# A change to a kernel

A Trainium2 kernel in raw Bass. Each change is traced through the code before it is run; then its result is given, and at the end why.

## The inputs

From the reference program:

~~~python
D_MODEL = 1024
BATCH = 1
SEQ = 256
DEPTH = 2
CHUNK = 64
N_MIXERS = 2
N_ATTN_LAYERS = (DEPTH + 1) // 2
N_REC_LAYERS = DEPTH // 2
N_HEADS = 16
HEAD_DIM = D_MODEL // N_HEADS
LEFT_CHUNKS = 8
BAND_CHUNKS = LEFT_CHUNKS + 1
BAND = BAND_CHUNKS * CHUNK
MAX_REL_DIST = 128
N_REL = 2 * MAX_REL_DIST + 1
NEG_INF = -1e30
D_RNN = D_MODEL
N_RG_BLOCKS = 8
RG_BLOCK = D_RNN // N_RG_BLOCKS
CONV_WIDTH = 4
RG_C = 8.0
D_FF = 4 * D_MODEL
RMS_EPS = 1e-6
DEPTH_2 = 1
N_MEM = 256
EPS = 1e-6
GLA_HEADS = 4
GLA_DK = D_MODEL // (2 * GLA_HEADS)
GLA_DV = D_MODEL // GLA_HEADS
GLA_RANK = 16
GLA_GATE_NORM = 16.0
GLA_CHUNK = 64
DSA_HEADS = 8
DSA_KV_HEADS = 2
DSA_HD = D_MODEL // DSA_HEADS
IDX_HEADS = 8
IDX_DIM = 64
TOPK_MAX = 256
Q_BLOCK = 128
REL_BUCKETS = 32
REL_MAX_DIST = 128
X_HEADS = 4
X_HD = D_MODEL // X_HEADS
N_BRANCH = 3
W_IN_COLS = 11352
_drawn_inputs = setup_inputs
def setup_inputs(seed=0):
    out = dict(first_inputs(seed))
    for name, value in second_inputs(seed + 1).items():
        if name != "x":
            out[name + "_2"] = value
    return out
def setup_inputs(seed=0):
    import zlib
    import numpy as np
    out = dict(_drawn_inputs(seed))
    spreads = {}
    factors = {'rec_b_ga': 21.372,
     'rec_b_gx': 5.686,
     'g_mem_2': 8.0,
     'b_gla_a_2': 8.0,
     'g_gla_2': 8.0,
     'rel_bias_2': 6.223}
    for name, (base, spread) in spreads.items():
        noise = np.random.default_rng([zlib.crc32(name.encode()), seed]).standard_normal(out[name].shape)
        drawn = base * np.exp(spread * noise) if base else spread * noise
        out[name] = __import__('jax').numpy.asarray(drawn.astype(out[name].dtype))
    for name, factor in factors.items():
        out[name] = (out[name] * factor).astype(out[name].dtype)
    return out
~~~

## The kernel

This version passes the check below. Parts that the changes do not touch are left out, as marked.

~~~python
from contextlib import ExitStack
from math import log
import numpy as np
import concourse.bass as bass
from concourse import mybir
P = 128
S = 256
D = 1024
NC = D // P
F32 = mybir.dt.float32
F32R = mybir.dt.float32r
ALU = mybir.AluOpType
ACT = mybir.ActivationFunctionType
AX = mybir.AxisListType.X
RAW, HIS, BT = 5, 3, 3
TILE = 2048
HALF = TILE // 2
# ... lines 18 to 33 left out
def plan():
# ... lines 35 to 42 left out
    out += [("dz", i) for i in range(4)] + [("dq", 3)] + [("xq", i) for i in range(4)] + [("gz", i) for i in range(4)]
    for i in range(4):
        out += [("ta", i), ("wd", i)]
    out += [("xz", i) for i in range(4)] + [("tg", 0), ("tg", 1)]
    out += [("wg", 0), ("wg", 1), ("tg", 2), ("tg", 3), ("wg", 2), ("wg", 3)]
    return out + [("tx", i) for i in range(4)] + [("wx", i) for i in range(4)] + [("wf", i) for i in range(4)]
PLAN = plan()
TILES = len(PLAN)
T_OF = {key: t for t, key in enumerate(PLAN)}
SPLITS = ["mix0", "mem", "mlp0", "mix1", "mlp1", "pre"]
TT = [(0, 256), (256, 384)]
CAUSAL = [(256, 0), (0, 128), (128, 256)]
CROSS = [(256, 0), (0, 128), (384, 256), (128, 384)]
# ... lines 56 to 62 stand in the diff
NST = {"gla": 0, "mlp0": 0, "mix1": 10, "mlp1": 20, "final": 30, "post": 50, "mix0": 60, "mem": 62}
class Side:
    def __init__(self, eng):
        self.eng, self.passed = eng, {}
    def wait_ge(self, sem, n):
        if n > self.passed.get(sem, 0):
            self.passed[sem] = n
            self.eng.wait_ge(sem, n)
def build(nc, A, out):
    ctx = ExitStack()
    def sem(name):
        return ctx.enter_context(nc.semaphore(name))
    raw_in = [sem(f"raw_in{i}") for i in range(RAW)]
    hi_cut, lo_cut, tile_used = sem("hi_cut"), sem("lo_cut"), sem("tile_used")
    first_hi, first_lo = sem("first_hi"), sem("first_lo")
    filled = [sem(f"filled{b}") for b in range(8)]
    freed = [sem(f"freed{b}") for b in range(8)]
    x_in = sem("x_in")
    ones_in, vec_in, ident_in, gmask_in, mem_in, h_in = (
        sem("ones_in"), sem("vec_in"), sem("ident_in"), sem("gmask_in"), sem("mem_in"), sem("h_in"))
    gatew_in, cm_in, out_done = sem("gatew_in"), sem("cm_in"), sem("out_done")
    bo_in, gf_in, gp_in, bo_added = sem("bo_in"), sem("gf_in"), sem("gp_in"), sem("bo_added")
# ... lines 85 to 90 stand in the diff
    h_added, ssq_made, ms_made, tok_rstd, hn_made = sem("h_added"), sem("ssq_made"), sem("ms_made"), sem("tok_rstd"), sem("hn_made")
    u_scaled, h_normed, bt_made = sem("u_scaled"), sem("h_normed"), sem("bt_made")
    sp_log, sp_made = sem("sp_log"), sem("sp_made")
    exp_made, p_made, o_high = sem("exp_made"), sem("p_made"), sem("o_high")
    z_made, z_high, z_low = sem("z_made"), sem("z_high"), sem("z_low")
    tap_made, xc_made, t_made = sem("tap_made"), sem("xc_made"), sem("t_made")
    gi_made, a_made, aa_made, mass_made, root_made, drive_made = (
        sem("gi_made"), sem("a_made"), sem("aa_made"), sem("mass_made"), sem("root_made"), sem("drive_made"))
    y_made, hs_gated, g_high, g_low = sem("y_made"), sem("hs_gated"), sem("g_high"), sem("g_low")
    score_read, mask_made, both_made = sem("score_read"), sem("mask_made"), sem("both_made")
    w_made, sum_made, ep_made, en_made, ex_made, kd_made = (
        sem("w_made"), sem("sum_made"), sem("ep_made"), sem("en_made"), sem("ex_made"), sem("kd_made"))
    d_high, d_low, silu_made = sem("d_high"), sem("d_low"), sem("silu_made")
    gsq_made, gms_made = sem("gsq_made"), sem("gms_made")
    merged_made, cross_min = sem("merged_made"), sem("cross_min")
    mv_high, mv_low, pt_high = sem("mv_high"), sem("mv_low"), sem("pt_high")
    mk_high, mk_low, xq_high, xq_low = sem("mk_high"), sem("mk_low"), sem("xq_high"), sem("xq_low")
    pair_made, pair_high, pair_low = sem("pair_made"), sem("pair_high"), sem("pair_low")
    zx_made, ox_gated, ox_high, ox_low = sem("zx_made"), sem("ox_gated"), sem("ox_high"), sem("ox_low")
    f_high, f_low, res_made = sem("f_high"), sem("f_low"), sem("res_made")
# ... lines 111 to 117 left out
    def place(name, off, free, dt=F32):
        return nc.alloc_sbuf_tensor_at(name, [P] + list(free), dt, offset=off)
    o_raw = region(RAW * 4 * TILE)
    o_hi = region(HIS * 4 * TILE)
    o_slot = [region(8192) for _ in range(15)]
    raw = [place(f"raw_{i}", o_raw + i * 8192, [TILE]) for i in range(RAW)]
    lo = [place(f"lo_{i}", o_raw + i * 8192, [TILE], F32R) for i in range(RAW)]
    hi = [place(f"hi_{i}", o_hi + i * 8192, [TILE], F32R) for i in range(HIS)]
    def slot(name, i, free=(NC, S), dt=F32, off=0):
        return place(name, o_slot[i] + off, free, dt)
    def small(name, free, dt=F32):
        n = 4
        for f in free:
            n *= f
        return place(name, region((n + 31) // 32 * 32), free, dt)
# ... lines 133 to 138 stand in the diff
    sq = [place(f"sq{i}", o_sq + 1024 * i, [S]) for i in range(4)]
    junk2 = place("junk2", o_tmp, [2, P])
    junk = [place(f"junk{i}", o_sq + 2048 * i, [512]) for i in range(2)]
    L = [small(f"L{i}", [512]) for i in range(2)]
    o_pt0 = top[0]
    PT = [small("PT0", [512])]
    o_pt1 = top[0]
    PT += [small("PT1", [512])]
    o_bt = region(BT * 1024)
    bt = [place(f"bt{i}", o_bt + 1024 * i, [S]) for i in range(BT)]
    stat = small("stat", [16, 8])
    nst = small("nst", [64])
    tmp = [place(f"tmp{i}", o_tmp + 1024 * i, [S]) for i in range(5)]
    epsc = small("epsc", [1])
    dec = small("dec", [2, 4, 4])
    sp_ = small("sp_", [24])
# ... lines 155 to 158 left out
    rms_t = slot("rms_t", 4, [S], off=6144)
    rstd = {"mix0": slot("rstd_x", 4, [S], off=4096), "mem": place("rstd_mem", o_pt1, [S])}
# ... lines 161 to 163 left out
    first, second_ = slot("first", 10, [3 * S + 16]), slot("second", 10, [2 * S], off=3584)
    gains = first[:, 3 * S:3 * S + NC]
    front = [slot("front1", 10, [5 * S], off=5632), slot("front2", 10, [5 * S], off=10752), slot("front3", 5, [5 * S])]
# ... lines 167 to 173 left out
    mk, mv = slot("mk", 3), slot("mv", 4, [2, D])
    bo = slot("bo", 6, [D], off=4096)
    zf = [slot(f"zf{i}", 5, [S], off=1024 * i) for i in range(4)]
    zr = [slot(f"zr{i}", 6, [S], off=1024 * i) for i in range(4)]
    zh = [slot(f"zh{i}", 7, [2, S], F32R, off=2048 * i) for i in range(3)]
    zl = [slot(f"zl{i}", 10, [2, S], F32R, off=2048 * i) for i in range(3)]
    hn = slot("hn", 8, [2, D])
    u, gF = slot("u", 9, [2, D]), slot("gF", 14, [D])
    XW = S + 3
    xbr = slot("xbr", 5, [NC, XW])
    xc, rg, ig, tt, yb = slot("xc", 7), slot("rg", 8), slot("ig", 9), slot("tt", 10), slot("yb", 11)
    gh, gl = slot("gh", 5, dt=F32R), slot("gl", 8, dt=F32R)
    sqs = [place("sqs", o_tmp, [4, S]), yb[:, 4:8, :]]
# ... lines 187 to 192 stand in the diff
    dq, iq = slot("dq", 6), slot("iq", 7, [4, S])
    dk, dv = slot("dk", 7, [2, S], off=4096), slot("dv", 7, [2, S], off=6144)
    sz = slot("sz", 8)
    T2 = slot("T2", 9, [8, 256])
    yh, yl = slot("yh", 10, dt=F32R), slot("yl", 11, dt=F32R)
    reset = slot("reset", 11, [S])
    gq, gk = slot("gq", 12, [4, S]), slot("gk", 12, [4, S], off=4096)
    gv = slot("gv", 13, [2, D])
    gb, kd = slot("gb", 14, [4, S]), slot("kd", 14, [4, S], off=4096)
    xq = slot("xq", 6)
    mkh, mkl = slot("mkh", 14, dt=F32R), slot("mkl", 3, dt=F32R)
    xqa, xqb, xql = place("xqa", o_tmp, [4, S], F32R), slot("xqb", 9, [4, S], F32R, off=4096), slot("xql", 6, dt=F32R)
    xqh = [(xqa, xqa, xqb, xqb)[n][:, 2 * (n % 2):2 * (n % 2) + 2, :] for n in range(4)]
# ... lines 206 to 209 left out
    at = [slot(f"at{i}", 9, [3, P], off=1536 * i) for i in range(2)]
# ... lines 211 to 217 left out
    bank = [ctx.enter_context(nc.psum_tensor(f"bank{i}", [P, 512], F32)) for i in range(8)]
# ... lines 219 to 222 left out
    full, free, bank_of, tile_end, bt_at = {}, {}, {}, {}, {}
# ... lines 224 to 229 left out
    def pe():
        PE = nc.tensor
        p = Side(PE)
        fills, reads = [0] * 8, [0] * 8
        tiles_n, read_by = [0], {}
        def fill(key, b, read=None):
            if b in read_by:
                p.wait_ge(*read_by.pop(b))
            p.wait_ge(freed[b], reads[b])
            fills[b] += 1
            full[key], bank_of[key] = (filled[b], fills[b]), bank[b]
            if key[0] in ROWS_ADDED:
                read_by[b] = (h_added, ROWS_ADDED[key[0]] + b + 1)
            elif read:
                read_by[b] = read
            else:
                reads[b] += 1
                free[key] = (freed[b], reads[b])
            return filled[b]
        def mm3(o, ah, al, bh, bl, start, stop):
            PE.matmul(o, ah, bh, start=start, stop=False)
            PE.matmul(o, ah, bl, start=False, stop=False)
            return PE.matmul(o, al, bh, start=False, stop=stop)
# ... lines 253 to 256 left out
        def feature(t, x, j, b, k_):
            wh, wl = hi[t % HIS], lo[t % RAW]
# ... lines 259 to 261 left out
            if k_ < NC - 1:
                PE.matmul(bank[b][:, :], wh[:, c:c + P], both_, start=k_ == 0, stop=False, skip_group_check=True)
                return PE.matmul(bank[b][:, 0:S], wl[:, c:c + P], x[:, k_, 0, :], start=False, stop=False, skip_group_check=True)
            PE.matmul(bank[b][:, 0:S], wl[:, c:c + P], x[:, k_, 0, :], start=False, stop=False, skip_group_check=True)
            return PE.matmul(bank[b][:, :], wh[:, c:c + P], both_, start=False, stop=True, skip_group_check=True)
        def plain(name, i, x, banks, within=()):
            t = T_OF[name, i]
            wh, wl = hi[t % HIS], lo[t % RAW]
            for j in range(2):
                done = fill((name, 2 * i + j), banks[j])
# ... lines 272 to 280 left out
        def half(name, i, j, x, b, ks=range(NC), last=False):
            t = T_OF[name, i]
            if ks[0] == 0:
                fill((name, 2 * i + j), b)
            wh, wl = hi[t % HIS], lo[t % RAW]
            def high(k_):
                p.wait_ge(hi_cut, cut_at(t, k_ // 4))
                c = k_ * 256 + j * 128
                return PE.matmul(bank[b][:, :], wh[:, c:c + P], x[:, k_, :, :].rearrange("p a b -> p (a b)"),
# ... lines 290 to 292 left out
            for k_ in ks:
                p.wait_ge(lo_cut, cut_at(t, k_ // 4))
                c = k_ * 256 + j * 128
                PE.matmul(bank[b][:, 0:S], wl[:, c:c + P], x[:, k_, 0, :], start=False, stop=False, skip_group_check=True)
# ... lines 297 to 304 left out
        def cols_as_ready(name, i, x, banks, split):
            t = T_OF[name, i]
            done = [fill((name, 2 * i + j), banks[j]) for j in range(2)]
# ... lines 308 to 314 left out
        def first_rows(t):
            for j in range(4 * t, 4 * t + 4):
# ... lines 317 to 319 left out
                for s_ in range(2):
                    b = 2 * c + s_
                    if kk == 0:
                        fill(("wv", b), b)
                    PE.matmul(bank[b][:, :], xh[:, kk, s_ * P:(s_ + 1) * P], hi[t][:, w], start=kk == 0, stop=False)
                p.wait_ge(x_low, low_at("mix0", kk))
                for s_ in range(2):
                    PE.matmul(bank[2 * c + s_][:, :], xl[:, kk, s_ * P:(s_ + 1) * P], hi[t][:, w], start=False, stop=False)
                p.wait_ge(first_lo, j + 1)
                for s_ in range(2):
                    r = slice(s_ * P, (s_ + 1) * P)
                    m = PE.matmul(bank[2 * c + s_][:, :], xh[:, kk, r], lo[t][:, w], start=False, stop=False)
            used(t, m)
        def value_rows(i):
            t = T_OF["wv", i]
            wh, wl = hi[t % HIS], lo[t % RAW]
            order = [(c, s_) for c in range(2) for s_ in range(2)]
            for k_ in range(2):
# ... lines 338 to 340 left out
                for c, s_ in order:
                    w, r = slice(k_ * D + c * 512, k_ * D + (c + 1) * 512), slice(s_ * P, (s_ + 1) * P)
                    PE.matmul(bank[2 * c + s_][:, :], xh[:, kk, r], wh[:, w], start=False, stop=False)
                    PE.matmul(bank[2 * c + s_][:, :], xl[:, kk, r], wh[:, w], start=False, stop=False)
                p.wait_ge(lo_cut, cut_at(t, k_))
                for c, s_ in order:
                    w, r = slice(k_ * D + c * 512, k_ * D + (c + 1) * 512), slice(s_ * P, (s_ + 1) * P)
                    m = PE.matmul(bank[2 * c + s_][:, :], xh[:, kk, r], wl[:, w], start=False, stop=kk == NC - 1)
# ... lines 349 to 354 left out
        def tokens(name, i, x, banks, ts=(0, 1)):
            t = T_OF[name, i]
            c, part = i // 2, i % 2
            wh, wl = hi[t % HIS], lo[t % RAW]
            for s_, k_ in [(s_, k_) for s_ in ts for k_ in range(4)]:
                b = banks[s_]
                if part == 0 and k_ == 0:
                    fill((name, c, s_), b)
                p.wait_ge(lo_cut, cut_at(t, k_ // 2))
                w, r = slice(k_ * 512, (k_ + 1) * 512), slice(s_ * P, (s_ + 1) * P)
                kk = 4 * part + k_
                m = mm3(bank[b][:, :], x[0][:, kk, r], x[1][:, kk, r], wh[:, w], wl[:, w],
                        part == 0 and k_ == 0, part == 1 and k_ == 3)
                if part and k_ == 3:
                    m.then_inc(filled[b], 1)
            if ts[-1] == 1:
                if part:
                    tile_end[t] = full[name, c, 1]
                else:
                    used(t, m)
        def rows(name, i, n, xh_, xl_, cs=(0, 1), ks=(0, 1), last=1):
            t = T_OF[name, i]
            wh, wl = hi[t % HIS], lo[t % RAW]
            order = [(c, s_) for c in cs for s_ in range(2)]
            for k_ in ks:
                p.wait_ge(lo_cut, cut_at(t, k_))
                for c, s_ in order:
                    b = 2 * c + s_
                    if i == 0 and k_ == 0:
                        fill((name, b), b)
# ... lines 385 to 392 left out
                used(t, m)
        def total(name, first):
            done = fill(("sum", name), 6)
            p.wait_ge(sq_added, first + 7)
            PE.matmul(bank[6][:, 0:S], ones[:, :], sq[3][:, :], start=True, stop=True).then_inc(done, 1)
        def scores(qT, kT, b, key):
            done = fill(key, b)
            PE.matmul(bank[b][:, 0:256], qT[:, P:S], kT, start=True, stop=True)
            PE.matmul(bank[b][:, 256:384], qT[:, 0:P], kT[:, 0:P], start=True, stop=True,
                      skip_group_check=True).then_inc(done, 1)
        def turn(n, blocks, b=5):
            p.wait_ge(p_made, n + 1)
            done = fill(("turn", n), b)
# ... lines 406 to 411 stand in the diff
            return PE.matmul(o[:, P:S], V[:, 1, a:b], PT[n % 2][:, 256:384], start=False, stop=True)
        def turned(name, src, c, ready, banks, read):
            p.wait_ge(*ready)
            for m_ in range(2):
                b = banks[m_]
                done = fill(("turned", name, 2 * c + m_), b, read[m_])
                for e in range(4):
                    j, s_ = 4 * c + 2 * m_ + e // 2, e % 2
                    m = PE.transpose(bank[b][:, e * P:(e + 1) * P], src[:, s_, j * P:(j + 1) * P], ident[:, :])
                m.then_inc(done, 1)
        def turned_x(name, src, ready, n0):
            for c in range(2):
                turned(name, src, c, (ready, n0 + 2 * c + 2), (2 * c, 2 * c + 1),
                       [(x_low, low_at(name, 4 * c + 1)), (x_low, low_at(name, 4 * c + 3))])
        X, M = (xh, xl), (mh, ml)
        p.wait_ge(warm_set, 1)
        for i in range(2):
            PE.matmul(bank[7][:, :], warm[:, 0:P], warm[:, :], start=True, stop=True)
# ... lines 430 to 440 left out
        def pair_scores(j):
# ... lines 442 to 444 left out
            done = [fill(("s", 2 * j + e), (4, 6)[e]) for e in range(2)]
            for a, b, n, c in ((P, S, S, 0), (0, P, P, 256)):
                for e in range(2):
                    r = slice(64 * e, 64 * e + 64)
                    m = PE.matmul(bank[(4, 6)[e]][:, c:c + n], q[r, j, a:b], k[r, j, 0:n], start=True, stop=True, skip_group_check=True)
                    if c:
                        m.then_inc(done[e], 1)
        def pair_av(j):
            for e in range(2):
                p.wait_ge(*free["turn", 2 * j + e])
            done = fill(("av", j), 7)
            for kb, c, e_ in ((0, 0, 256), (1, 256, 384)):
                for e in range(2):
                    n = 2 * j + e
                    m = PE.matmul(bank[7][64 * e:64 * e + 64, S - (e_ - c):S], v[:, kb, n * 64:n * 64 + 64], PT[e][:, c:e_],
# ... lines 460 to 465 left out
        for j in range(9):
# ... lines 467 to 475 left out
            if j:
                turn(2 * j - 2, CAUSAL)
            if j == 8:
                turn(15, CAUSAL, 4)
# ... lines 480 to 483 left out
            if 0 < j < 8:
                turn(2 * j - 1, CAUSAL)
# ... lines 486 to 508 left out
        def gates(n):
            p.wait_ge(xc_made, n + 1)
            p.wait_ge(gatew_in, 16)
            for m, b in ((0, 6 * (1 - n % 2)), (1, 7 - 6 * (n % 2))):
                done = fill(("gate", n, m), b)
                PE.matmul(bank[b][:, 0:S], gw[:, m, n, :], xc[:, n, :], start=True, stop=True).then_inc(done, 1)
# ... lines 515 to 519 left out
        plain("rin", 4, X, (4, 5), (6, 7))
        for i in range(5, 8):
            plain("rin", i, X, (2, 3) if i % 2 else (4, 5))
        for i in range(2):
            tokens("mv", i, M, (7, 6))
# ... lines 525 to 528 left out
        tokens("mv", 2, M, (7, 6))
        tokens("mv", 3, M, (7, 6), (0,))
        turned_x("pre", hn, hn_made, 4)
        tokens("mv", 3, M, (7, 6), (1,))
# ... lines 533 to 536 left out
        done = fill(("iw", 0), 1)
        for j in range(2):
            m = PE.transpose(bank[1][:, 32 * j:32 * j + 32], low[0:32, j * P:(j + 1) * P], ident[0:32, 0:32])
        m.then_inc(done, 1)
        def index_heads(first):
            for j in (first // 2, first // 2 + 1):
                p.wait_ge(*free["iq", j])
                done = [fill(("is", 2 * j + e), (6, 7, 2, 3)[2 * (j % 2) + e]) for e in range(2)]
                for a, b, n, c in ((P, S, S, 0), (0, P, P, 256)):
                    for e in range(2):
                        r = slice(64 * e, 64 * e + 64)
                        m = PE.matmul(bank_of["is", 2 * j + e][:, c:c + n], iq[r, j, a:b], ik[r, 0:n], start=True, stop=True, skip_group_check=True)
# ... lines 549 to 555 left out
        for j in range(2):
            done = fill(("dv", j), 4 + j)
            for k_ in range(NC):
                p.wait_ge(lo_cut, cut_at(t, k_ // 4))
                w, r = slice(k_ * 256, (k_ + 1) * 256), slice(j * P, (j + 1) * P)
                m = mm3(bank[4 + j][:, 0:S], xh[:, k_, r], xl[:, k_, r], hi[t % HIS][:, w], lo[t % RAW][:, w],
# ... lines 562 to 567 left out
            cols("gq", i, X2, (4, 5))
        def decay_sums():
            p.wait_ge(cm_in, 48)
            done = [fill(("ga", n), (6, 7, 0, 1)[n]) for n in range(4)]
            for n in range(4):
                r = slice(32 * n, 32 * n + 16)
                PE.matmul(bank[(6, 7, 0, 1)[n]][:, 0:S], up[r, :], low[r, :], start=True, stop=True).then_inc(done[n], 1)
        cols("gk", 0, X2, (4, 5))
        cols("gk", 1, X2, (0, 1))
        for i in range(4):
            tokens("gv", i, X, (4, 5) if i < 2 else (2, 3))
            if i == 0:
                decay_sums()
# ... lines 581 to 587 stand in the diff
                else:
                    half(name, a, b, X2, (6, 3)[b])
            if i < 8:
# ... lines 591 to 607 stand in the diff
            p.wait_ge(kd_made, n + 1)
            done = fill(("gat", n), 0)
            for j in range(2):
                m = PE.matmul(bank[0][:, j * P:(j + 1) * P], kd[:, n, j * P:(j + 1) * P], gq[:, n, j * P:(j + 1) * P],
                              start=True, stop=True, skip_group_check=True)
            m.then_inc(done, 1)
            done = fill(("gax", n), 1)
            PE.matmul(bank[1][:, 0:P], gk[:, n, 0:P], gk[:, n, P:S], start=True, stop=True).then_inc(done, 1)
        def g_second(n):
            p.wait_ge(*free["gat", n])
            p.wait_ge(*free["gax", n])
            done = fill(("go", n), 3)
            v_, a_ = gv[:, :, n * 256:(n + 1) * 256], at[n % 2]
            PE.matmul(bank[3][:, 0:256], a_[:, 0, :], v_[:, 0, :], start=True, stop=False, skip_group_check=True)
            PE.matmul(bank[3][:, 256:512], a_[:, 1, :], v_[:, 1, :], start=False, stop=False, skip_group_check=True)
            PE.matmul(bank[3][:, 256:512], a_[:, 2, :], v_[:, 0, :], start=False, stop=True, skip_group_check=True).then_inc(done, 1)
        def g_turn(n):
            p.wait_ge(pair_made, 2 * n + 2)
            b = n % 2
            done = fill(("gt", n), b, (pair_low, 2 * n + 2))
            for m_ in range(2):
                for j in range(2):
                    c = n * 256 + m_ * P
                    m = PE.transpose(bank[b][:, m_ * 256 + j * P:m_ * 256 + j * P + P], og[:, j, c:c + P], ident[:, :])
# ... lines 632 to 635 left out
        for n in range(4):
            g_first(n)
            tokens("ta", n, X, (4, 5))
            g_second(n)
            tokens("wd", n, Y, (6, 7))
        cols("xz", 0, X2, (2, 3))
        p.wait_ge(*free["mv", 1, 1])
        for i in range(6):
            for name, a, b in CROSS_STEPS[i]:
                if name == "tg":
                    tokens("tg", a, X, (2, 3), (b,))
                else:
                    half(name, a, b, X2, (2, 3)[b])
            if i < 4:
                p.wait_ge(mk_low, i + 1)
                p.wait_ge(xq_low, i + 1)
                done = fill(("s", 24 + i), 4)
                for j, c in ((1, 0), (0, 256)):
                    for k_ in range(2):
                        n, r, o = 2 * i + k_, slice(j * P, (j + 1) * P), bank[4][:, c:c + 256]
                        PE.matmul(o, xqh[i][:, k_, r], mkh[:, n, :], start=k_ == 0, stop=False, skip_group_check=True)
                        PE.matmul(o, xqh[i][:, k_, r], mkl[:, n, :], start=False, stop=False, skip_group_check=True)
                        m = PE.matmul(o, xql[:, n, r], mkh[:, n, :], start=False, stop=k_ == 1, skip_group_check=True)
                m.then_inc(done, 1)
            if 1 <= i <= 4:
                turn(24 + i - 1, CROSS)
            if i >= 2:
                n = i - 2
                p.wait_ge(mv_low, n + 1)
                p.wait_ge(*free["turn", 24 + n])
                for m_ in range(2):
                    b = 6 + m_
                    done = fill(("xo", 2 * n + m_), b)
# ... lines 669 to 674 left out
        tokens("tg", 1, X, (2, 3))
        p.wait_ge(pair_low, 8)
        for n in range(2):
            tokens("wg", n, Y, (6, 7))
        for n in range(2):
            tokens("tg", 2 + n, X, (4, 5))
        for n in range(2):
            tokens("wg", 2 + n, Y, (0, 1))
        for n in range(4):
            tokens("tx", n, X, (2, 3) if n < 2 else (4, 5))
        p.wait_ge(ox_low, 4)
        X2_ = (xh2, xl2)
        for n in range(3):
            tokens("wx", n, X2_, (6, 7) if n < 2 else (4, 5))
        turned("merged", merged, 0, (merged_made, 2), (6, 7), [(f_low, 1), (f_low, 2)])
        tokens("wx", 3, X2_, (4, 5))
# ... lines 691 to 696 left out
        for s_, c in ((0, 0), (0, 1), (1, 0), (1, 1)):
            r = slice(s_ * P, (s_ + 1) * P)
            for i in (2, 3):
                t = T_OF["wf", i]
                p.wait_ge(f_low, i + 1)
                for k_ in range(2):
                    p.wait_ge(lo_cut, cut_at(t, k_))
                    w = slice(k_ * D + c * 512, k_ * D + (c + 1) * 512)
                    m = mm3(bank[2 * c + s_][:, :], fh[:, 2 * i + k_, r], fl[:, 2 * i + k_, r], hi[t % HIS][:, w], lo[t % RAW][:, w],
                            False, i == 3 and k_ == 1)
            m.then_inc(filled[2 * c + s_], 1)
    def act():
        ACTE = nc.scalar
# ... lines 710 to 716 left out
        def hi_to(n):
            while cut[0] < min(n, 2 * TILES):
                g = cut[0]
                u_, c = g // 2, slice((g % 2) * HALF, (g % 2 + 1) * HALF)
                if u_ >= HIS:
                    a.wait_ge(*tile_end[u_ - HIS])
                if u_ >= 2:
                    a.wait_ge(raw_in[u_ % RAW], 16 * (u_ // RAW + (u_ % RAW >= 2)))
                ACTE.activation(hi[u_ % HIS][:, c], raw[u_ % RAW][:, c], ACT.Copy).then_inc(hi_cut, 1)
# ... lines 726 to 730 left out
        def copy(dst, key, scale=1.0, func=ACT.Copy, **kw):
            a.wait_ge(*full[key])
            ACTE.activation(dst, bank_of[key][:, 0:S], func, scale=scale, **kw).then_inc(free[key][0], 1)
        def copy_tokens(dst, name, c):
            for s_ in range(2):
                a.wait_ge(*full[name, c, s_])
                o, e = bank_of[name, c, s_][:, :], dst[:, s_, c * 512:(c + 1) * 512]
# ... lines 738 to 740 left out
                else:
                    i = ACTE.activation(e, o, ACT.Copy)
                i.then_inc(free[name, c, s_][0], 1)
        def second(*key, scale=1.0, func=ACT.Copy, **kw):
# ... lines 745 to 751 left out
        def square(name, src, j):
# ... lines 753 to 755 left out
            if j == 0:
                ACTE.activation(sq[3][:, :], src[0], ACT.Square).then_inc(sq_made, 1)
# ... lines 758 to 760 left out
            ACTE.activation(sq[j % 3][:, :], src[j], ACT.Square).then_inc(sq_made, 1)
# ... lines 762 to 767 left out
        def high(src, dst, gain_name, j):
            ACTE.activation(dst[:, j, :], src, ACT.Identity, scale=gain(gain_name, j)).then_inc(x_high, 1)
        def square_sum(src, o):
# ... lines 771 to 774 left out
            ACTE.activation(junk[n % 2][:, :], src, ACT.Square, accum_out=nst[:, o:o + 1]).then_inc(ssq_made, 1)
        def squares(name, src, n0, at):
            for n in range(4):
# ... lines 778 to 780 left out
                square_sum(src[:, s_, r], o)
        def token_rstd(a0, n, dst, scale, m):
# ... lines 783 to 785 left out
            ACTE.activation(nst[:, dst:dst + n], nst[:, a0:a0 + n], ACT.Exp, scale=-0.5).then_inc(tok_rstd, 1)
# ... lines 787 to 792 left out
        def soft(n, tiles):
            Lb, s_ = L[n % 2], stat[:, n % 16, :]
# ... lines 795 to 797 left out
        def turned(n, width):
            a.wait_ge(*full["turn", n])
            ACTE.activation(PT[n % 2][:, 0:width], bank_of["turn", n][:, 0:width], ACT.Copy).then_inc(free["turn", n][0], 1)
        ACTE.preload_act_table_set(LOGS)
        for j in range(8):
# ... lines 803 to 806 left out
            ACTE.activation(hi[j // 4][:, c:c + 512], w_of[j], ACT.Copy).then_inc(first_hi, 1)
# ... lines 808 to 839 left out
        for j in range(9):
            name, t = ATTN_TILES[j]
            for e in range(2):
# ... lines 843 to 845 left out
                if e == 0 and j >= 2:
                    a.wait_ge(*full["av", j - 2])
                    ACTE.activation(oh[:, j - 2, :], bank[7][:, 0:S], ACT.Copy).then_inc(o_high, 1)
# ... lines 849 to 859 left out
        ACTE.activation(oh[:, 7, :], bank[7][:, 0:S], ACT.Copy).then_inc(o_high, 1)
        at_tile("wo", 3)
        inverse_root("mem")
        def mlp(n, m):
# ... lines 864 to 870 left out
            for i in range(17):
                if i < 16:
# ... lines 873 to 875 left out
                    for j in range(2):
# ... lines 877 to 880 left out
                        ACTE.activation(zh[i % 3][:, j, :], zf[c % 4][:, :], ACT.Copy).then_inc(z_high, 1)
# ... lines 882 to 936 left out
        def gated(n0):
            for n in (n0, n0 + 1):
                a.wait_ge(hs_gated, n + 1)
                ACTE.activation(gh[:, n, :], tt[:, n, :], ACT.Copy).then_inc(g_high, 1)
# ... lines 941 to 955 left out
        for n in range(4):
            s_, r = half_of(n % 2, n // 2)
            for b_, (src, ready, at_) in enumerate(((h, h_added, 12), (u, u_scaled, 0))):
                a.wait_ge(ready, at_ + n + 1)
                o = f0 + 4 * b_ + 2 * s_ + n // 2
                square_sum(src[:, s_, r], o)
# ... lines 962 to 1022 left out
        kept("gk", 1)
        for i in range(4):
            at_tile("gv", i)
            if i % 2:
                copy_tokens(gv, "gv", i // 2)
            decay_sum(i)
            if i:
                decayed(i - 1)
        hi_to(2 * (T_OF["dz", 0] + HIS))
        decayed(3)
        for i in range(4):
            kept("dz", i)
            if i % 2:
# ... lines 1036 to 1054 stand in the diff
        for i in range(1, 4):
            at_tile("gz", i)
            if i % 2:
                for s_ in range(2):
                    _, r = half_of(s_, i // 2)
                    a.wait_ge(*full["gz", i // 2, s_])
                    ACTE.activation(szt[:, s_, r], bank_of["gz", i // 2, s_][:, :], ACT.Silu).then_inc(free["gz", i // 2, s_][0], 1)
        def g_first(n):
            a.wait_ge(*full["gax", n])
            if n >= 2:
                a.wait_ge(*full["go", n - 2])
            ACTE.activation(at[n % 2][:, 2, :], bank[1][:, 0:P], ACT.Copy).then_inc(freed[1], 1)
        def g_second(n):
            r, o = slice(n * 256, (n + 1) * 256), NST["gla"] + 2 * n
            a.wait_ge(*full["go", n])
            ACTE.activation(og[:, :, r], bank[3][:, :].rearrange("p (a b) -> p a b", a=2), ACT.Copy).then_inc(freed[3], 1)
# ... lines 1071 to 1075 left out
        def mk_highs(n):
# ... lines 1077 to 1080 left out
            ACTE.activation(mkh[:, c, :], mk[:, c, :], ACT.Copy).then_inc(mk_high, 1)
        def xq_highs(n):
# ... lines 1083 to 1086 left out
            a.wait_ge(*free["xq", 2 * n + 1])
            ACTE.activation(xqh[n], xq[:, 2 * n:2 * n + 2, :], ACT.Copy).then_inc(xq_high, 1)
# ... lines 1089 to 1093 left out
        def gate(name, c, dst, before=None):
            for s_ in range(2):
# ... lines 1096 to 1098 left out
                ACTE.activation(dst[s_], bank_of[name, c, s_][:, :], ACT.Sigmoid).then_inc(free[name, c, s_][0], 1)
        Ls = [L[0][:, :], L[1][:, :]]
# ... lines 1101 to 1119 left out
        for i in range(6):
# ... lines 1121 to 1126 left out
            if 1 <= i <= 4:
                n = i - 1
                a.wait_ge(*full[("dav", 6 + n) if n < 2 else ("xo", 2 * n - 3)])
                a.wait_ge(*full["turn", 24 + n])
                ACTE.activation(pth[n % 2][:, :], bank_of["turn", 24 + n][:, :], ACT.Copy).then_inc(pt_high, 1)
            if i < 4:
# ... lines 1133 to 1136 left out
                ACTE.activation(mvh[:, :, r], mv[:, :, r], ACT.Copy).then_inc(mv_high, 1)
# ... lines 1138 to 1150 left out
        for n in range(4):
            a.wait_ge(ox_gated, n + 1)
            ACTE.activation(xh2[:, 2 * n:2 * n + 2, :], ox[:, 2 * n:2 * n + 2, :], ACT.Copy).then_inc(ox_high, 1)
# ... lines 1154 to 1162 left out
        def f_highs(c):
            for b in (2 * c, 2 * c + 1):
                key = ("turned", "merged", b)
                a.wait_ge(*full[key])
                ACTE.activation(fh[:, 2 * b:2 * b + 2, :], bank_of[key][:, :].rearrange("p (a b) -> p a b", a=2),
                                ACT.Copy).then_inc(f_high, 1)
# ... lines 1169 to 1187 left out
    def dve():
# ... lines 1189 to 1196 left out
        def lo_to(n):
            while cut[0] < min(n, 2 * TILES):
                g = cut[0]
                u_, c = g // 2, slice((g % 2) * HALF, (g % 2 + 1) * HALF)
                d.wait_ge(hi_cut, g - 3)
                DVE.tensor_tensor(lo[u_ % RAW][:, c], raw[u_ % RAW][:, c], hi[u_ % HIS][:, c].bitcast(F32),
# ... lines 1203 to 1208 left out
        def joined(dst, *key, scale=None):
            d.wait_ge(bt_made, bt_at[key] + 1)
            first, rest = bank_of[key][:, 0:S], bt[bt_at[key] % BT][:, :]
            if scale is None:
                DVE.tensor_tensor(dst, first, rest, ALU.add).then_inc(free[key][0], 1)
            else:
                DVE.scalar_tensor_tensor(out=dst, in0=first, scalar=scale, in1=rest, op0=ALU.mult, op1=ALU.add).then_inc(free[key][0], 1)
        def split_low(split, src, dst_h, dst_l, gain_name, j):
            d.wait_ge(x_high, low_at(split, j))
            DVE.scalar_tensor_tensor(out=dst_l[:, j, :], in0=src, scalar=gain(gain_name, j), in1=dst_h[:, j, :].bitcast(F32),
                                     op0=ALU.mult, op1=ALU.subtract).then_inc(x_low, 1)
        def by_token(name, n):
            d.wait_ge(rstd_made, n)
            d.wait_ge(ident_in, 16)
            for s_ in range(2):
                o = NST[name] + s_
                x = DVE.tensor_tensor_reduce(out=junk2[:, s_, :], in0=rstd[name][:, s_ * P:(s_ + 1) * P], in1=ident[:, :], scale=1.0,
# ... lines 1226 to 1252 left out
        def normed(src, at_):
            for n in range(4):
                s_, r = half_of(n % 2, n // 2)
                DVE.tensor_scalar(hn[:, s_, r], src[:, s_, r], nst[:, at_ + s_:at_ + s_ + 1], None, ALU.mult).then_inc(hn_made, 1)
        def soft(n, tiles):
            Lb, s_ = L[n % 2], stat[:, n % 16, :]
# ... lines 1259 to 1263 left out
            i.then_inc(p_made, 1)
# ... lines 1265 to 1306 left out
        for j in range(9):
            name, t = ATTN_TILES[j]
            for e in range(2):
                at_half(name, t, e)
                if j < 8:
                    i = 2 * j + e
                    Lb, s_ = L[e], stat[:, i % 16, :]
                    d.wait_ge(*full["s", i])
                    d.wait_ge(toep_cut, i // 4 + 1)
                    if j:
                        d.wait_ge(*full["turn", i - 2])
# ... lines 1318 to 1480 left out
        def kept(dst, name, i, scale=None):
            for n in (2 * i, 2 * i + 1):
                joined(dst[:, n, :], name, n, scale=scale)
# ... lines 1484 to 1510 left out
        def top8(r):
            src = sc if r == 0 else wk_
            own()
            for j, (c, e) in enumerate(TT):
                step(DVE.max(mx8[:, j, :], src[:, c:e]))
            for j, (c, e) in enumerate(TT):
                d.wait_ge(v_step, steps[0] - 1 + (1 if j else 0))
                x = DVE.match_replace(wk_[:, c:e], mx8[:, j, :], src[:, c:e], TAKEN)
# ... lines 1519 to 1571 left out
            d.wait_ge(ep_made, n + 1)
            DVE.scalar_tensor_tensor(out=gq[:, n, :], in0=gq[:, n, :], scalar=128 ** -0.5, in1=ep[:, :], op0=ALU.mult,
                                     op1=ALU.mult).then_inc(kd_made, 1)
        for i in range(4):
            lo_to(2 * (T_OF["gv", i] + HIS))
            decay_sum(i)
            if i:
                decayed(i - 1)
        lo_to(2 * (T_OF["dz", 0] + HIS))
        decayed(3)
        for i in range(4):
            at_tile("dz", i)
            kept(sz, "dz", i)
# ... lines 1585 to 1591 stand in the diff
                    joined(dq[:, 2 * t + j, :], "dq", 2 * t + j, scale=128 ** -0.5)
                elif name == "xq":
                    d.wait_ge(*full["s", 16 + 2 * t + j])
                    joined(xq[:, 2 * t + j, :], "xq", 2 * t + j, scale=1.0 / 16)
            if i < 8:
                n = 16 + i
# ... lines 1598 to 1609 stand in the diff
                d.wait_ge(*full["dav", n])
                d.wait_ge(silu_made, n // 4 + 1)
                if n >= 2:
                    d.wait_ge(d_low, n - 1)
                DVE.tensor_tensor(tmp[n % 2][:, :], bank[7][:, 0:S], sz[:, n, :], ALU.mult).then_inc(freed[7], 1)
            if i < 8:
                soft(16 + i, TT)
        d_split(7)
        for i in range(1, 4):
            at_tile("gz", i)
        def g_first(n):
            d.wait_ge(*full["gat", n])
            d.wait_ge(gmask_in, 16)
# ... lines 1623 to 1632 left out
        def xq_lows(n):
            c = slice(2 * n, 2 * n + 2)
            d.wait_ge(xq_high, n + 1)
            DVE.tensor_tensor(xql[:, c, :], xq[:, c, :], xqh[n].bitcast(F32), ALU.subtract).then_inc(xq_low, 1)
        def to_m(name, c):
            gate = {"wd": "ta", "wg": "tg", "wx": "tx"}[name]
            for s_ in range(2):
                _, r = half_of(s_, c)
                sg = sgx[:, c, s_, :] if name == "wx" else L[s_][:, :]
# ... lines 1642 to 1671 left out
        def g_gated(n):
            r, o = slice(n * 256, (n + 1) * 256), NST["gla"] + 8 + 2 * n
            d.wait_ge(gms_made, 1)
            for j in range(2):
                d.wait_ge(*free["gz", n // 2, j])
# ... lines 1677 to 1680 left out
            for m_ in range(2):
                DVE.scalar_tensor_tensor(out=yl[:, 2 * n + m_, :], in0=bank[n % 2][:, m_ * S:(m_ + 1) * S], scalar=gain("g_gla_2", m_),
                                         in1=yh[:, 2 * n + m_, :].bitcast(F32), op0=ALU.mult, op1=ALU.subtract).then_inc(pair_low, 1)
        def pt_lows(n):
            d.wait_ge(pt_high, n + 1)
            DVE.tensor_tensor(ptl[n % 2][:, :], bank_of["turn", 24 + n][:, :], pth[n % 2][:, :].bitcast(F32),
                              ALU.subtract).then_inc(free["turn", 24 + n][0], 1)
        for i in range(6):
            for name, t, j in CROSS_STEPS[i]:
                at_half(name, t, j)
                if name == "xz":
                    to_zx(2 * t + j)
            if i < 4:
# ... lines 1694 to 1699 stand in the diff
                DVE.tensor_reduce(s_[:, 0:2], Lb[:, :].rearrange("p (a b) -> p a b", a=2), AX, ALU.min).then_inc(cross_min, 1)
                if i:
                    pt_lows(i - 1)
                soft(n, [(0, 256), (256, 512)])
                r = slice(i * 256, i * 256 + 256)
                d.wait_ge(mv_high, i + 1)
                DVE.tensor_tensor(mvl[:, :, r], mv[:, :, r], mvh[:, :, r].bitcast(F32), ALU.subtract).then_inc(mv_low, 1)
            if i < 2:
                xq_lows(2 + i)
            if i == 4:
                pt_lows(3)
            if 1 <= i <= 4:
                g_gated(i - 1)
# ... lines 1713 to 1774 left out
    def pool():
# ... lines 1776 to 1783 left out
        def by_rows(dst, name, j, norm, n, done):
            g.wait_ge(*free[name, j])
            g.wait_ge(rstd_made, n)
            POOL.tensor_tensor(dst[:, j, :], dst[:, j, :], rstd[norm][:, :], ALU.mult).then_inc(done, 1)
# ... lines 1788 to 1826 left out
    def sp():
        SP = nc.sync
        s = Side(SP)
        def load(u_):
            name, i = PLAN[u_]
            if u_ >= RAW:
                s.wait_ge(*tile_end[u_ - RAW])
            SP.dma_start(raw[u_ % RAW][:, :], A[name][i]).then_inc(raw_in[u_ % RAW], 16)
        SP.dma_start(first[:, :], A["first"][:, 0:3 * S + 16]).then_inc(first_in[0], 16)
        SP.dma_start(second_[:, :], A["second"]).then_inc(first_in[1], 16)
        for k_ in range(3):
            SP.dma_start(front[k_][:, :], A["front"][:, k_, :]).then_inc(first_in[k_ + 2], 16)
        SP.dma_start(hx[:, 4:NC, :], A["xT"]).then_inc(x_in, 16)
        SP.dma_start(vec[:, :], A["vec"]).then_inc(vec_in, 16)
        load(2)
        SP.dma_start(ones[:, :], A["ones"]).then_inc(ones_in, 16)
        SP.dma_start(ident[:, :], A["ident"]).then_inc(ident_in, 16)
        SP.dma_start(gmask[:, :], A["gmask"]).then_inc(gmask_in, 16)
# ... lines 1845 to 1851 stand in the diff
                SP.dma_start(T[:, 4 * i:4 * i + 4, :], A["T"][:, 4 * i:4 * i + 4, :]).then_inc(toep_in[i], 16)
            if u_ == T_OF["wo", 0]:
                SP.dma_start(h[:, :, :], A["x"].rearrange("(s p) d -> p s d", p=P)).then_inc(h_in, 16)
            if u_ == T_OF["w1_0", 8]:
                SP.dma_start(bo[:, :], bass.AP(A["bo"].tensor, 0, [[0, P], [1, D]])).then_inc(bo_in, 16)
            if u_ == T_OF["w1_1", 8]:
                SP.dma_start(gF[:, :], bass.AP(A["gF"].tensor, 0, [[0, P], [1, D]])).then_inc(gf_in, 16)
            if u_ == T_OF["wf", 0]:
                s.wait_ge(ox_gated, 4)
                SP.dma_start(gP[:, :], bass.AP(A["gP"].tensor, 0, [[0, P], [1, D]])).then_inc(gp_in, 16)
        for n in range(4):
            s_, r = half_of(n // 2, n % 2)
            s.wait_ge(res_made, n + 1)
            SP.dma_start(out[s_ * P:(s_ + 1) * P, r], res[:, s_, r]).then_inc(out_done, 16)
# ... lines 1866 to 1876 left out
def constants():
# ... lines 1878 to 1882 left out
    return {
        "ones": np.ones((P, P), f), "ident": np.eye(P, dtype=f),
# ... lines 1885 to 1899 left out
def kernel(**inputs):
# ... lines 1901 to 1905 left out
    gq, gk, gv, ga, gz, dq, dk, dv, iq, ik, iw, dz, xq, xz, ta, tg, tx = [win[:, cuts[i]:cuts[i + 1]] for i in range(17)]
# ... lines 1907 to 1914 left out
    arrays = {
# ... lines 1916 to 1922 left out
        "xq": by_cols(xq), "gz": by_quads(gz), "tg": by_quads(ta), "wg": by_quads(a["w_gla_out_2"][0]),
# ... lines 1924 to 1939 left out
~~~

## The check

Each version is built for the chip and then run in the instruction-level simulator with its race detector on. The run must end, and the outputs must be finite and agree with the reference within bounds. A version can fail by a data race, a semaphore race, a deadlock, NaN or inf, wrong values, a read of memory that it has not written, or a refusal by the build. The simulator fills memory that was never written with NaN and refuses most reads of bytes that still belong to an earlier tile.

## Change 1, to the kernel above

~~~diff
--- before.py
+++ after.py
@@ -56,7 +56,9 @@
 ROWS_ADDED = {"wo": 0, "w2_0": 4, "rout": 8, "w2_1": 12}
 ATTN_TILES = [(name, i) for i in range(1, 4) for name in ("wk", "wq")] + [("wo", i) for i in range(3)]
 DSA_STEPS = [[("dq", 3, 0), ("dq", 3, 1)], [("xq", 0, 0), ("xq", 0, 1)]]
-DSA_STEPS += [[("xq", i, j)] for i in range(1, 4) for j in range(2)] + [[("gz", 0, 0)], [("gz", 0, 1)]]
+DSA_STEPS += [[("xq", i, j)] for i in range(1, 4) for j in range(2)] + [[("gz", 0, 0)], [("gz", 0, 1)], [("gz", 1, 0)]]
+MOVES = {T_OF["xq", 0] + RAW: [0], T_OF["xq", 1] + RAW: [1, 2], T_OF["xq", 2] + RAW: [3, 4], T_OF["xq", 3] + RAW: [5, 6],
+         T_OF["gz", 0] + RAW: [7]}
 INDEX_STEPS = [("dk", 0), ("dk", 1), ("dq", 0), ("dq", 1)]
 CROSS_STEPS = [[("xz", 1, 0)], [("xz", 1, 1)], [("xz", 2, 0), ("xz", 2, 1)], [("xz", 3, 0), ("xz", 3, 1)],
                [("tg", 0, 0)], [("tg", 0, 1)]]
@@ -85,6 +87,7 @@
     toep_in, toep2_in, toep_cut = [sem(f"toep_in{i}") for i in range(4)], sem("toep2_in"), sem("toep_cut")
     first_in, warm_set, kq_scaled, q_scaled, mk_scaled, tok_made = (
         [sem(f"first_in{i}") for i in range(5)], sem("warm_set"), sem("kq_scaled"), sem("q_scaled"), sem("mk_scaled"), sem("tok_made"))
+    turner_made, p_moved = sem("turner_made"), sem("p_moved")
     eps_set, v_step, a_step = sem("eps_set"), sem("v_step"), sem("a_step")
     x_high, x_low = sem("x_high"), sem("x_low")
     sq_made, sq_added, rstd_made = sem("sq_made"), sem("sq_added"), sem("rstd_made")
@@ -133,6 +136,7 @@
     vec = small("vec", [NV])
     ones = small("ones", [P])
     ident = small("ident", [P])
+    turner = small("turner", [P], F32R)
     gmask = small("gmask", [P])
     o_sq = region(4 * 1024)
     o_tmp = region(5 * 1024)
@@ -187,6 +191,7 @@
     merged = slot("merged", 5, [2, D])
     ik, low = slot("ik", 5, [S]), slot("low", 5, [S], off=1024)
     sc, wk_, cm = [slot(f"sc{n}", 5, [384], off=2048 + 1536 * n) for n in range(3)]
+    Lt = [slot(f"Lt{n}", 5, [384], F32R, off=3584 + 1536 * n) for n in range(2)]
     rl = [slot(f"rl{n}", 10, [384], off=1536 * n) for n in range(2)]
     iw, mx8 = slot("iw", 10, [2, 32], off=3072), slot("mx8", 10, [2, 8], off=3328)
     up = slot("up", 10, [P], off=4096)
@@ -406,6 +411,12 @@
             for src, dst in blocks:
                 m = PE.transpose(bank[b][:, dst:dst + P], L[n % 2][:, src:src + P], ident[:, :])
             m.then_inc(done, 1)
+        def turn_moved(i):
+            p.wait_ge(p_moved, 16 * (i + 1))
+            done = fill(("turn", 16 + i), 5)
+            for src, dst in CAUSAL:
+                m = PE.transpose(bank[5][:, dst:dst + P].bitcast(F32R), Lt[i % 2][:, src:src + P], turner[:, :])
+            m.then_inc(done, 1)
         def weigh(n, o, V, a, b):
             p.wait_ge(*free["turn", n])
             PE.matmul(o, V[:, 0, a:b], PT[n % 2][:, 0:256], start=True, stop=False)
@@ -581,7 +592,8 @@
         for i in range(4):
             cols("dz", i, X2, (0, 1) if i % 2 else (4, 5))
         p.wait_ge(*free["dv", 1])
-        for i in range(10):
+        p.wait_ge(turner_made, 1)
+        for i in range(11):
             for name, a, b in DSA_STEPS[i]:
                 if name == "gz":
                     tokens("gz", a, X, (6, 3), (b,))
@@ -591,17 +603,15 @@
                 p.wait_ge(*free["dq", i])
                 p.wait_ge(*free["dk", i // 4])
                 scores(dq[:, i, :], dk[:, i // 4, :], 4, ("s", 16 + i))
-            if 1 <= i < 8:
-                turn(16 + i - 1, CAUSAL)
-            if i >= 2:
-                n = i - 2
+            if 2 <= i < 10:
+                turn_moved(i - 2)
+            if i >= 3:
+                n = i - 3
                 c = (n // 4) * 128
                 p.wait_ge(*free["turn", 16 + n])
                 done = fill(("dav", n), 7)
                 weigh(16 + n, bank[7][:, 0:S], dv, c, c + 128).then_inc(done, 1)
-            if i == 8:
-                turn(16 + i - 1, CAUSAL)
-        tokens("gz", 1, X, (6, 3))
+        tokens("gz", 1, X, (6, 3), (1,))
         for i in range(2, 4):
             tokens("gz", i, X, (2, 7))
         def g_first(n):
@@ -1036,19 +1046,20 @@
                 a.wait_ge(*free["dz", 2 * i + 1])
                 ACTE.activation(sz[:, 2 * i - 2:2 * i + 2, :], sz[:, 2 * i - 2:2 * i + 2, :], ACT.Silu).then_inc(silu_made, 1)
         ACTE.preload_act_table_set(LOGS)
-        for i in range(10):
+        ACTE.activation(turner[:, :], ident[:, :], ACT.Copy).then_inc(turner_made, 1)
+        for i in range(11):
             for name, t, j in DSA_STEPS[i]:
                 at_half(name, t, j)
                 if name != "gz":
                     second(name, 2 * t + j, scale={"dq": 128 ** -0.5, "xq": 1.0 / 16}[name])
-            if 1 <= i <= 8:
-                n = i - 1
+            if 2 <= i <= 9:
+                n = i - 2
                 a.wait_ge(*full[("av", 7) if n < 2 else ("dav", n - 2)])
                 turned(16 + n, 384)
             if i < 8:
                 a.wait_ge(*free["s", 16 + i])
                 soft(16 + i, TT)
-            n = i - 2
+            n = i - 3
             if n >= 0:
                 a.wait_ge(*free["dav", n])
                 ACTE.activation(yh[:, n, :], tmp[n % 2][:, :], ACT.Copy).then_inc(d_high, 1)
@@ -1585,7 +1596,7 @@
         def d_split(n):
             d.wait_ge(d_high, n + 1)
             DVE.tensor_tensor(yl[:, n, :], tmp[n % 2][:, :], yh[:, n, :].bitcast(F32), ALU.subtract).then_inc(d_low, 1)
-        for i in range(10):
+        for i in range(11):
             for name, t, j in DSA_STEPS[i]:
                 at_half(name, t, j)
                 if name == "dq":
@@ -1598,12 +1609,15 @@
                 Lb, s_ = L[n % 2], stat[:, n % 16, :]
                 d.wait_ge(*full["s", n])
                 d.wait_ge(both_made, i + 1)
-                d.wait_ge(*full["turn", n - 2])
+                if i < 2:
+                    d.wait_ge(*full["turn", n - 2])
+                else:
+                    d.wait_ge(p_moved, 16 * (i - 1))
                 for m, (c, e) in enumerate(TT):
                     x = DVE.tensor_tensor_reduce(out=Lb[:, c:e], in0=bank[4][:, c:e], in1=both[n % 2][:, c:e], scale=-1.0,
                                                  scalar=3.4e38, op0=ALU.add, op1=ALU.min, accum_out=s_[:, m:m + 1])
                 x.then_inc(freed[4], 1)
-            n = i - 2
+            n = i - 3
             if n >= 0:
                 if n:
                     d_split(n - 1)
@@ -1694,6 +1708,7 @@
                 n = 24 + i
                 Lb, s_ = L[n % 2], stat[:, n % 16, :]
                 d.wait_ge(*full["s", n])
+                d.wait_ge(p_moved, 16 * 8)
                 d.wait_ge(*full["turn", n - 2])
                 DVE.tensor_scalar(Lb[:, :], bank[4][:, :], -1.0, None, ALU.mult).then_inc(freed[4], 1)
                 d.wait_ge(*free["s", n])
@@ -1845,7 +1860,15 @@
         load(3)
         load(4)
         SP.dma_start(mem[:, :, :], A["memT"]).then_inc(mem_in, 16)
+        def move(i):
+            n = 16 + i
+            if i >= 2:
+                s.wait_ge(*full["turn", n - 2])
+            s.wait_ge(p_made, n + 1)
+            SP.dma_start(Lt[i % 2][:, :].bitcast(F32), L[n % 2][:, 0:384]).then_inc(p_moved, 16)
         for u_ in range(5, TILES):
+            for i in MOVES.get(u_, ()):
+                move(i)
             load(u_)
             if 5 <= u_ < 9:
                 i = u_ - 5
~~~

### Trace

1. The diff in order.
- `DSA_STEPS` gains an eleventh entry, `("gz", 1, 0)`, and `MOVES` maps five load indices to moves 0 to 7.
- Two semaphores are added, `turner_made` and `p_moved`.
- `turner` is a [128] F32R small tile of 512 bytes.
- `Lt[0]`, `Lt[1]` are [384] F32R views of slot 5 at bytes 3584 and 5120.
- PE gains `turn_moved(i)`, which waits `p_moved`, fills bank 5 and transposes `Lt[i % 2]` by `turner`.
- The PE loop has 11 trips, turning at `i - 2` and weighing at `i - 3`. The tail `gz 1` call keeps only `(1,)`.
- ACT makes `turner` and shifts its turned copies and `yh` copies by one trip.
- DVE waits `p_moved` in place of `full["turn", n - 2]` from trip 2, shifts its gated product, and waits 128 before the cross scores.
- SP gains `move(i)`, a DMA from `L[n % 2]` to `Lt[i % 2]`.

2. `gz` bookkeeping. Could splitting tile 1 drop a fill or an end mark? In `tokens`, tile 1 has `part == 1`, so no fill occurs. The `(0,)` call ends with its increment on bank 6. The later `(1,)` call increments bank 3 and sets `tile_end[t]`. The same two groups are closed in the same banks.

3. SP order and deadlock. Put `xq 0` at tile t, so `xq 3` is t+3 and `gz 0` is t+4; RAW is 5.
- Move 0 stands before load t+5, moves 1 and 2 before t+6, moves 3 and 4 before t+7, moves 5 and 6 before t+8, move 7 before t+9.
- Move 2 needs `p_made` 19 (trip 2) and `full["turn", 16]`, which PE gives in trip 2 after move 0. The tiles needed in trip 2 reach about t+4 with HIS of 3, already loaded.
- Move 6 needs trip 6, whose cutting reaches t+5, issued before it.
- Move 7 follows load t+8, which waits `tile_end` of `xq 3`, met in PE trip 7. PE asks for 128 only in trip 9.
No cycle appears in the printed waits.

4. Operands. `turner` is written by ACT as F32R, and PE waits `turner_made` 1. The transpose has F32R data, F32R identity and a bank view of F32R. The DMA has F32 on both sides through `Lt[i % 2][:, :].bitcast(F32)`, which fits the Trainium skill's DMA page: casts are only for the GpSimd queue, and a float32r destination counts as a cast. Four-byte elements fill PSUM words. No printed line makes the build refuse this.

5. Bytes of `Lt`. `wk_` is at 3584 and `cm` at 5120 in slot 5, so `Lt[0]` lies on `wk_` and `Lt[1]` on `cm`. Does anything still read them? The last reads of `wk_` and `cm`, and the code that makes `both`, are among the left-out lines. `sc` stays untouched at 2048 to 3584. This remains open and carries no verdict.

6. Reuse of `Lt` and `L`. Move i, for i of 2 or more, waits `full["turn", 14 + i]`, which is the last transpose of `Lt[i % 2]` from turn i-2. That closes the overwrite of `Lt`. For `L`, DVE trip i waits `p_moved` 16(i-1), meant to say that moves 0 to i-2 have finished reading. With i=2 that is 16 for move 0, and with i=7 it is 96 for move 5. The thresholds are numerically right if increments arrive move by move.

7. Do increments arrive move by move? Each move does `.then_inc(p_moved, 16)` on one semaphore. Take moves 0 and 1.
- Move 0 is issued once `p_made` reaches 17.
- SP then does load t+5, which waits `tile_end` of `xq 0`, a PE event of trip 1.
- Move 1 waits `p_made` 18, made by DVE in trip 1. That trip waits `full["turn", 15]`, since its `i < 2` branch applies, and never `p_moved`. Move 1 has no `i >= 2` wait.
Nothing therefore orders the issue of move 1 after completion of move 0.

8. First reader: `turn_moved(0)` does `p.wait_ge(p_moved, 16)` in PE trip 2, and DVE trip 2 also waits 16. With both moves outstanding, 32 increments may come. The skill's DMA page says that engines finish independently, that completion is not FIFO per issuing engine, and that two DMAs in flight sharing one semaphore let the wait for the first pass on the second's early increments. Eight from move 0 and eight from move 1 satisfy 16 while parts of `Lt[0]` have not landed.

9. A middle trip. Move 4 waits `full["turn", 18]`, which follows `p_moved` 48, so moves 0 to 2 are done. Move 3 may still be in flight when move 4 is issued, as move 4's `p_made` 21 comes from DVE trip 4, whose wait is only 48. `turn_moved(3)` asks for 64, which moves 3 and 4 can both feed. The last pair ends differently: `turn_moved(7)` asks for 128, the full total, which no mixture can meet early.

10. Does another line close it? The waits on SP between moves are `tile_end`, `p_made` and `full["turn", n - 2]`. The last reaches back two moves, never one. By contrast `raw_in` has one semaphore per slot, with reuse behind `tile_end`, so successive loads on one of them are ordered by a consumer. `cm_in` is waited only at 48, a total. `p_moved` has neither protection.

11. Weighing. Step counts, deadlock and operands hold in the printed lines; the slot 5 overlay stays undecided by left-out lines. The firm fault is the single `p_moved` with two moves in flight and intermediate thresholds 16 to 112. It is first met at moves 0 and 1 against the wait for 16. Missing data would follow from that wait, but the ambiguous wait is the root and should be reported first. The forecast is a semaphore race.

Verdict before the run: it fails with a semaphore race (chance of passing: 22 in 100).

### Result

The version failed with a semaphore race.

~~~text
SemaphoreRace: SP (I-10654) increments semaphore 157:p_moved from 16 to 32 and is not ordered after PE (I-4726)'s wait for it >= 16, which can be met by SP (I-10650) (incremented it to 16) and also by this update: on hardware the wait may pass after either.
~~~

## Trying a fix

Steps 7 and 8 found this: moves 0 and 1 are SP's I-10650 and I-10654, and the wait is I-4726, `turn_moved(0)`. A repair needs one completion semaphore per `Lt` slot, since `full["turn", n - 2]` already orders moves two apart; that also mends steps 9's thresholds.

~~~diff
--- before.py
+++ after.py
@@ -88,5 +88,5 @@
     first_in, warm_set, kq_scaled, q_scaled, mk_scaled, tok_made = (
         [sem(f"first_in{i}") for i in range(5)], sem("warm_set"), sem("kq_scaled"), sem("q_scaled"), sem("mk_scaled"), sem("tok_made"))
-    turner_made, p_moved = sem("turner_made"), sem("p_moved")
+    turner_made, p_moved = sem("turner_made"), [sem(f"p_moved{i}") for i in range(2)]
     eps_set, v_step, a_step = sem("eps_set"), sem("v_step"), sem("a_step")
     x_high, x_low = sem("x_high"), sem("x_low")
@@ -413,5 +413,5 @@
             m.then_inc(done, 1)
         def turn_moved(i):
-            p.wait_ge(p_moved, 16 * (i + 1))
+            p.wait_ge(p_moved[i % 2], 16 * (i // 2 + 1))
             done = fill(("turn", 16 + i), 5)
             for src, dst in CAUSAL:
@@ -1613,5 +1613,5 @@
                     d.wait_ge(*full["turn", n - 2])
                 else:
-                    d.wait_ge(p_moved, 16 * (i - 1))
+                    d.wait_ge(p_moved[i % 2], 16 * (i // 2))
                 for m, (c, e) in enumerate(TT):
                     x = DVE.tensor_tensor_reduce(out=Lb[:, c:e], in0=bank[4][:, c:e], in1=both[n % 2][:, c:e], scale=-1.0,
@@ -1709,5 +1709,5 @@
                 Lb, s_ = L[n % 2], stat[:, n % 16, :]
                 d.wait_ge(*full["s", n])
-                d.wait_ge(p_moved, 16 * 8)
+                d.wait_ge(p_moved[n % 2], 16 * 4)
                 d.wait_ge(*full["turn", n - 2])
                 DVE.tensor_scalar(Lb[:, :], bank[4][:, :], -1.0, None, ALU.mult).then_inc(freed[4], 1)
@@ -1866,5 +1866,5 @@
                 s.wait_ge(*full["turn", n - 2])
             s.wait_ge(p_made, n + 1)
-            SP.dma_start(Lt[i % 2][:, :].bitcast(F32), L[n % 2][:, 0:384]).then_inc(p_moved, 16)
+            SP.dma_start(Lt[i % 2][:, :].bitcast(F32), L[n % 2][:, 0:384]).then_inc(p_moved[i % 2], 16)
         for u_ in range(5, TILES):
             for i in MOVES.get(u_, ()):
~~~

Move i + 2 is issued only after turn i, which follows PE's wait for move i, and after DVE's trip i + 2 has passed its own wait. Each semaphore thus has one move in flight, and the counts run 16 to 64. One more semaphore is used. The slot 5 overlay on `wk_` and `cm`, and the values of the F32R transpose, rest on left-out lines and could still fail; a pass is more likely than not. Chance of passing: 70 in 100.

The patched version passed the check.

The run confirms the split of `p_moved` by `i % 2`: neither the reported race nor another fault appears; nothing was run on a chip. The patch cures the fault, because moves that share a semaphore are two apart. It gives up no overlap of neighbouring moves and no part of the change, and the printed lines show no other place to mend. The five hunks passed together; none was tested alone. One semaphore per `Lt` slot is not the only repair, as "A repair needs" has it: a wait on SP for the previous move's full count before each move would also order the increments, but it would give up the overlap of neighbouring moves, and it was not run.

## Why change 1 failed

The rule behind the message: an increment that a wait did not count must be ordered after that wait, or after the increments it counted. Before the change no DMA stood here: PE transposed `L` directly, and DVE's reuse waited `full["turn", n - 2]`, a count raised by one in-order engine. On a chip, `turn_moved(0)` could read a partly landed `Lt[0]` (not run).

The trace in hindsight. The forecast was right; steps 7 and 8 decided it. Step 9 is false where it says that `p_moved` 48 comes "so moves 0 to 2 are done": move 3 waits only `full["turn", 17]` and `p_made` 20, and DVE trip 3 waits only 32, so move 3 can be in flight with move 2 and feed the 48. Its point about moves 3 and 4 stands. Step 5's overlay of `Lt` on `wk_` and `cm`, and what steps 3 and 4 examined, the order of moves and loads and the operands, stay unchanged in the patched version, so the check accepts them. Step 10's "waited only at 48" for `cm_in` rests on the printed lines, with others left out.

To carry over. When a change puts successive DMAs on one semaphore with intermediate thresholds, check that each DMA's issue is ordered after the waits on the earlier counts, or after the increments that those waits counted. Where the reuse wait reaches back two buffers, one semaphore per buffer gives this, and so does a wait by the issuing engine for the previous DMA's full count.
